# A change to a kernel

A Trainium2 kernel in raw Bass. Each change is traced through the code before it is run; then its result is given, and at the end why.

## The inputs

From the reference program:

~~~python
D_MODEL = 1024
BATCH = 1
SEQ = 512
DEPTH = 1
CHUNK = 64
MIX_WIDTH = D_MODEL
HEAD_DIM = 64
ATTN_WIDTH = MIX_WIDTH // 2
RWKV_WIDTH = MIX_WIDTH - ATTN_WIDTH
ATTN_Q_HEADS = ATTN_WIDTH // HEAD_DIM
ATTN_KV_HEADS = 2
ATTN_GROUP = ATTN_Q_HEADS // ATTN_KV_HEADS
WINDOW = 128
WINDOW_CHUNKS = WINDOW // CHUNK
ROPE_THETA = 10000.0
RWKV_HEADS = RWKV_WIDTH // HEAD_DIM
RWKV_N = HEAD_DIM
D_DECAY_LORA = 32
D_AAA_LORA = 32
D_GATE_LORA = 96
D_FF = 2816
NORM_EPS = 1e-5
RWKV_GN_EPS = 64e-5
MASK_VALUE = -1e30
Q_COLS = ATTN_Q_HEADS * HEAD_DIM
KV_COLS = ATTN_KV_HEADS * HEAD_DIM
ATTN_COLS = Q_COLS + 2 * KV_COLS
RWKV_R_END = RWKV_WIDTH
RWKV_K_END = 2 * RWKV_WIDTH
RWKV_V_END = 3 * RWKV_WIDTH
RWKV_W_END = RWKV_V_END + D_DECAY_LORA
RWKV_A_END = RWKV_W_END + D_AAA_LORA
RWKV_COLS = RWKV_A_END + D_GATE_LORA
IN_COLS = ATTN_COLS + RWKV_COLS
kernel_name = "hymba_swa_sink_rwkv7_macaron"
~~~

The reference program's inputs, by name, type and shape:

~~~text
x: float32 [1, 512, 1024]
ffn1_norm: float32 [1024]
ffn1_w_gate: float32 [1024, 2816]
ffn1_w_up: float32 [1024, 2816]
ffn1_w_down: float32 [2816, 1024]
mix_norm: float32 [1024]
w_in: float32 [1024, 2464]
attn_sinks: float32 [8]
rwkv_shift_mu: float32 [1696]
rwkv_w0: float32 [512]
rwkv_w2: float32 [32, 512]
rwkv_a0: float32 [512]
rwkv_a2: float32 [32, 512]
rwkv_g2: float32 [96, 512]
rwkv_k_k: float32 [512]
rwkv_k_a: float32 [512]
rwkv_r_k: float32 [8, 64]
rwkv_ln_w: float32 [512]
rwkv_ln_b: float32 [512]
w_out: float32 [1024, 1024]
ffn2_norm: float32 [1024]
ffn2_w_gate: float32 [1024, 2816]
ffn2_w_up: float32 [1024, 2816]
ffn2_w_down: float32 [2816, 1024]
final_norm: float32 [1024]
~~~

## The kernel

This version passes the check below. Parts that the changes do not touch are left out, as marked.

~~~python
from contextlib import ExitStack
import numpy as np
import concourse.bass as bass
from concourse import mybir
P = 128
D = 1024
T = 512
FF = 2816
HD = 64
NH = 8
KD = D // P
KF = FF // P
CH = 64
NC = T // CH
NP = 4
BLK = 16
NB = CH // BLK
IN_TILES = 20
UP_UNIT = KD * P
DOWN_UNIT = KF // 2 * P
NORM_EPS = 1e-5
GN_EPS = 64e-5
KAPPA = float(np.exp(-0.5))
SCALE = HD ** -0.5
NEG = -1e30
ALU = mybir.AluOpType
ACT = mybir.ActivationFunctionType
AX_X = mybir.AxisListType.X
F32 = mybir.dt.float32
F32R = mybir.dt.float32r
LORA, KT, RT, VT, AK, AV, QT = 0, 2, 6, 10, 14, 15, 16
G0, LW0, A0, KK0, D0, E0, BON0, X0 = 20, 24, 28, 32, 36, 40, 44, 48
ARENA = 52
# ... lines 34 to 38 left out
RSW = G0 + 2
# ... lines 40 to 42 left out
GATE_BANK = [4, 5, 6, 7]
CHUNKS = [2, 3, 4, 5, 6, 7, 0, 1]
SWAP_Q = [G0, G0 + 1, G0 + 3, G0]
PARAMS = {}
# ... lines 47 to 51 left out
NPARAM = _at
CONST = {}
# ... lines 54 to 58 left out
NCONST = _at
PHASES = [("up1", 2 * KF, UP_UNIT), ("down1", 2 * KD, DOWN_UNIT), ("win", IN_TILES, UP_UNIT),
          ("wout", KD, UP_UNIT), ("up2", 2 * KF, UP_UNIT), ("down2", 2 * KD, DOWN_UNIT)]
FIRST_UNIT = {}
# ... lines 63 to 66 left out
NRAW = 4
NHL = 2
RESID = {1: 0, 2: 2 * KD, 3: 3 * KD}
GAIN = ("g1", "gm", "g2")
def constants():
    c = np.zeros((P, NCONST), np.float32)
    def put(name, v):
        c[:, CONST[name][0]:CONST[name][0] + CONST[name][1]] = v
# ... lines 75 to 93 left out
def head_selection():
    return (np.arange(NH)[:, None] == np.arange(NH * HD)[None, :] // HD).astype(np.float32)
def build(nc, xT, w, params, sinks, w2, a2, g2, const, selection, blocks_dram, inv_dram, invt_dram, out):
    ctx = ExitStack()
    with ctx:
        def keep(name, shape, dt=F32):
            return ctx.enter_context(nc.sbuf_tensor(name, shape, dt))
        def sem(name):
            return ctx.enter_context(nc.semaphore(name))
# ... lines 103 to 107 left out
        def overlay(*layouts):
            made = []
            for n, layout in enumerate(layouts):
                scope = ExitStack()
                made += [(ctx if n == len(layouts) - 1 else scope).enter_context(nc.sbuf_tensor(*t)) for t in layout]
                if n < len(layouts) - 1:
                    scope.close()
            return made
# ... lines 116 to 126 left out
        ps = [ctx.enter_context(nc.psum_tensor(f"ps{i}", [P, T], F32)) for i in range(8)]
        def C(name, rows=P):
            a, n = CONST[name]
            return cst[0:rows, a:a + n]
        def par_col(name, i, lo=0, hi=P):
            return par[lo:hi, PARAMS[name][0] + i:PARAMS[name][0] + i + 1]
        def par_at(name, i):
            a, n = PARAMS[name]
            return par[:, a:a + n][:, i:i + 1] if isinstance(i, int) else par[:, bass.ds(i + a, 1)]
        def par_all(name):
            a, n = PARAMS[name]
            return par[:, a:a + n]
        def tiles(first, n=4):
            return arena[:, first:first + n, :]
        def by_chunk(first):
            return tiles(first).rearrange("q p (n c) -> q p n c", c=CH)
        AR = armain[:, 0:8, :].rearrange("q a b -> q (a b)").rearrange("q (p n c) -> q p n c", p=NP, n=NC)
        BK = armain[:, 8:16, :].rearrange("q a b -> q (a b)").rearrange("q (p n c) -> q p n c", p=NP, n=NC)
        OFF = side[:, 7:11, :].rearrange("q a b -> q (a b)").rearrange("q (m c) -> q m c", c=CH)
        QQ = side[:, 3:7, :].rearrange("q a b -> q (a b)").rearrange("q (m c) -> q m c", c=CH)
        UV = armain[:, 8:16, :].rearrange("q a b -> q (a b)").rearrange("q (n p c) -> q n p c", n=NC, p=NP)
        MM = tiles(M0, 16).rearrange("q a b -> q (a b)").rearrange("q (n e p c) -> q n e p c", n=NC, e=2, p=NP)
        BT = tiles(BT0, 8).rearrange("q a b -> q (a b)").rearrange("q (n p c) -> q n p c", n=NC, p=NP)
        def mats(first):
            return tiles(first).rearrange("q a b -> q (a b)").rearrange("q (m c) -> q m c", c=CH)
        AT = mats(LW0)
        TT = mats(TT0)
        DI, DIT = mats(DI0), mats(DIT0)
        Y = tiles(DI0)
        SC = side[:, 0:3, :].rearrange("q a b -> q (a b)").rearrange("q (h k) -> q h k", h=NH)
        PT1 = side[:, 3:5, :].rearrange("q a b -> q (a b)").rearrange("q (h k) -> q h k", h=NH)
        PT0 = side[:, 5:7, :].rearrange("q a b -> q (a b)").rearrange("q (h k) -> q h k", h=NH)
        AB = arena[:, X0, :].rearrange("q (e s t) -> q e s t", e=2, s=BLK)
        TB = arena[:, X0 + 1, :].rearrange("q (e t j) -> q e t j", e=2, t=BLK)
        TBT = arena[:, X0 + 2, :].rearrange("q (e j t) -> q e j t", e=2, j=BLK)
        PROD = arena[:, X0 + 3, :]
        RS = side[:, 7, 0:256].rearrange("q (p c) -> q p c", p=NP)
        ST = side[:, 8, :].rearrange("q (b p c) -> q b p c", b=2, p=NP)
        VA = arena[:, LORA + 1, :].rearrange("q (i c) -> q i c", c=P)
        VB = arena[:, AV, :].rearrange("q (i c) -> q i c", c=P)
        HALF = small[:, 0:32].rearrange("q (p n) -> q p n", p=NP)
        FAC = small[:, 32:64].rearrange("q (p n) -> q p n", p=NP)
        MX, NMX, DEN, ESK = (small[:, 64 + 8 * i:72 + 8 * i] for i in range(4))
        OMKA = small[:, 96:100]
        SINK = small[:, 104:112]
        KS, KR, KX = (small[:, 112 + 32 * i:144 + 32 * i] for i in range(3))
        MS, NR, NX = (small[:, 208 + 4 * i:212 + 4 * i] for i in range(3))
        GN_SQ = armain[:, 0:4, :]
        GD = arena[0:96, LORA, :]
        WD = arena[96:128, LORA, :]
        AD = arena[0:32, LORA + 1, :]
# ... lines 178 to 240 left out
        inv_out, inv_in = sem("inv_out"), sem("inv_in")
        s_done, s_kept = sem("s_done"), sem("s_kept")
        mx_ready = sem("mx_ready")
        e_ready = sem("e_ready")
        p_ready = sem("p_ready")
        pt_done = sem("pt_done")
        pt0_done = sem("pt0_done")
        pt_act, pt_dve = sem("pt_act"), sem("pt_dve")
        o_done, o_kept = sem("o_done"), sem("o_kept")
        off_ready = sem("off_ready")
# ... lines 251 to 253 left out
        g2_in = sem("g2_in")
        g_done, g_kept = sem("g_done"), sem("g_kept")
        r_done, r_kept = sem("r_done"), sem("r_kept")
        u_done, u_dve, u_act = sem("u_done"), sem("u_dve"), sem("u_act")
# ... lines 258 to 265 left out
        mix_lo_done = sem("mix_lo_done")
        def ge(eng, s, v):
            if not (isinstance(v, int) and v <= 0):
                eng.wait_ge(s, v)
        def units(name):
            return FIRST_UNIT[name], dict((n, k) for n, k, _ in PHASES)[name] // NRAW
        block = ctx.enter_context(nc.Block())
        @block.sync
        def _(sp):
            sp.dma_start(par[:, :], params).then_inc(par_ready, 16)
            def load(name, i, j):
                n = dict((a, c) for a, _, c in PHASES)[name]
                ge(sp, lo_done, FIRST_UNIT[name] + NRAW * i + j + 1 - NRAW)
                sp.dma_start(raw[:, j, 0:n], w[name][NRAW * i + j]).then_inc(raw_ready[j], 16)
            def load_all(name, first=0):
                with sp.Fori(first, units(name)[1]) as i:
                    for j in range(NRAW):
                        load(name, i, j)
# ... lines 284 to 315 left out
            def swap(n, src, dst):
                for a in range(4):
                    b = a ^ 1
                    sp.dma_start(arena[32 * a:32 * a + 32, dst, :],
                                 arena[32 * b:32 * b + 32, src, :]).then_inc(swap_in[n], 16)
# ... lines 321 to 354 left out
        def _(pool):
            own = [0]
            def link(ins):
                own[0] += 1
                ins.then_inc(rope_own, 1)
                pool.wait_ge(rope_own, own[0])
            def diff(t):
                pool.wait_ge(proj, t + 1)
                ge(pool, shifted, t - 1)
                d, p = arena[:, DIFF0 + t % 2, :], arena[:, t, :]
                link(nc.gpsimd.tensor_tensor(d[:, 1:T], p[:, 0:T - 1], p[:, 1:T], ALU.subtract))
                nc.gpsimd.tensor_scalar(d[:, 0:1], p[:, 0:1], -1.0, None, ALU.mult).then_inc(diffed, 1)
# ... lines 367 to 398 left out
            pool.wait_ge(z_kept, 12)
            pool.wait_ge(g_kept, 4)
            for c in range(4):
                ins = nc.gpsimd.tensor_scalar(arena[:, BON0 + c, :], arena[:, BON0 + c, :], par_col("ln_b", c), None, ALU.add)
# ... lines 403 to 408 left out
        def _(act):
            A = nc.scalar
            def split(name, i, j):
                n = dict((a, c) for a, _, c in PHASES)[name]
                u = FIRST_UNIT[name] + NRAW * i + j
                act.wait_ge(raw_ready[j], 16 * (FIRST_UNIT[name] // NRAW + i + 1))
                ge(act, w_used, u + 1 - NHL)
                A.activation(w_hi[:, j % NHL, 0:n], raw[:, j, 0:n], ACT.Copy).then_inc(hi_done, 1)
            def silu(fbase, f, slot):
                act.wait_ge(gate_done, fbase + f + 1)
                A.activation(sil[:, slot, :], sil[:, slot, :], ACT.Silu).then_inc(silu_done, 1)
            def hid_high(fbase, f, slot):
                act.wait_ge(hid_done, fbase + f + 1)
                A.activation(hid_hi[:, f, :], tmp[:, slot, :], ACT.Copy).then_inc(hid_hi_done, 1)
            def square(n, d, slot):
                if n == 0:
                    act.wait_ge(x_ready[d], 16)
                else:
                    act.wait_ge(resid_done, RESID[n] + d + 1)
                ge(act, acc_done, KD * n + d - 1)
                if n < 3:
                    A.activation(h_hi[:, d, :], x[:, d, :], ACT.Copy, scale=par_at(GAIN[n], d)).then_inc(h_hi_done, 1)
                first = isinstance(d, int) and d == 0
                A.activation(acc[:, :] if first else sil[:, slot, :], x[:, d, :], ACT.Square).then_inc(sq_done, 1)
            def root(n):
                act.wait_ge(ms_done, n + 1)
                A.activation(NR, MS, ACT.Sqrt).then_inc(ms_root, 1)
            def krt_copy(n, bank, dst):
                act.wait_ge(krt_done, n + 1)
                A.activation(arena[0:NH, dst, :], bank[0:NH, :], ACT.Copy).then_inc(krt_kept, 1)
            def ffn(n, up, down, fbase):
                def up_body(i):
                    first = isinstance(i, int) and i == 0
                    split(up, i, 0)
                    if first:
                        if n == 2:
                            square(2, KD - 2, 0)
                            square(2, KD - 1, 1)
                    else:
                        silu(fbase, 2 * i - 1, 1)
                    split(up, i, 1)
                    if first:
                        root(n)
                    else:
                        hid_high(fbase, 2 * i - 1, 1)
                    split(up, i, 2)
# ... lines 455 to 457 left out
                def down_body(i):
# ... lines 459 to 463 left out
                    if first:
                        hid_high(fbase, KF - 1, 1)
                    else:
                        square(n + 1, 2 * i - 1, 1)
                    split(down, i, 2)
# ... lines 469 to 506 left out
                    act.wait_ge(cum_ready, 1)
                    A.activation(tiles(E0), tiles(D0), ACT.Exp, scale=KAPPA).then_inc(exps, 1)
                    A.activation(tiles(LW0), tiles(LW0), ACT.Exp, scale=-KAPPA).then_inc(exps, 1)
                if t == 12:
                    A.activation(tiles(D0), tiles(D0), ACT.Exp, scale=-KAPPA).then_inc(exps, 1)
                    A.activation(FAC[:, :, 0:NC - 1], FAC[:, :, 0:NC - 1], ACT.Exp, scale=-KAPPA).then_inc(exps, 1)
            act.wait_ge(w_used, FIRST_UNIT["wout"])
            act.wait_ge(early_b, 1)
            act.wait_ge(early_a, 1)
            for half in range(2):
                ns = slice(NC // 2 * half, NC // 2 * (half + 1))
                A.activation(BK[:, :, ns, 0:CH], by_chunk(A0)[:, :, ns], ACT.Copy).then_inc(ops_act, 1)
                A.activation(AR[:, :, ns, 0:CH], by_chunk(KK0)[:, :, ns], ACT.Copy).then_inc(ops_act, 1)
            act.wait_ge(vt_done, 2)
            act.wait_ge(roped, 1)
            A.activation(VA[:, :, :], ps[0][:, :].rearrange("q (i c) -> q i c", c=P), ACT.Copy).then_inc(vt_kept, 1)
            A.activation(VB[0:CH, 0:3, :], ps[1][0:CH, 0:3 * P].rearrange("q (i c) -> q i c", c=P),
                         ACT.Copy).then_inc(vt_kept, 1)
            act.wait_ge(ops_dve, 4)
            act.wait_ge(rk_ready, 4)
            for m, n in enumerate(CHUNKS):
                act.wait_ge(bt_done, m + 1)
                A.activation(BT[:, n, :, :], ps[4 + m % 4][:, :].rearrange("q (p c) -> q p c", p=NP), ACT.Copy).then_inc(bt_kept, 1)
            act.wait_ge(mm_done, NC)
            for n in range(NC):
                act.wait_ge(v_done, n + 1)
                A.activation(UV[CH:P, n, :, :], ps[6 + n % 2][0:CH, :].rearrange("q (p c) -> q p c", p=NP),
                             ACT.Copy).then_inc(v_kept, 1)
            def gate_copy(c):
                act.wait_ge(g_done, c + 1)
                A.activation(arena[:, G0 + c, :], ps[GATE_BANK[c]][:, :], ACT.Copy).then_inc(g_kept, 1)
            def pt_copy(m):
                i, e = m // 2, m % 2
                act.wait_ge(pt_done, m + 1)
                A.activation(PT1[:, 4 * e:4 * e + 4, :], ps[5][:, :].rearrange("q (h c) -> q h c", h=4),
                             ACT.Copy).then_inc(pt_act, 1)
            def o_copy(m):
                i, e = m // 2, m % 2
                act.wait_ge(o_done, m + 1)
                r = CH * e
                A.activation(arena[r:r + CH, QT:QT + 4, P * i:P * i + P],
                             ps[7][r:r + CH, :].rearrange("q (p c) -> q p c", p=NP), ACT.Copy).then_inc(o_kept, 1)
            for n in range(NC):
                i, e = n // 2, n % 2
                k0 = CH if i == 0 else 0
                if n == 0:
                    act.wait_ge(tt_kept, 12)
                    gate_copy(0)
                    gate_copy(1)
                act.wait_ge(u_done, n + 1)
                A.activation(UV[0:CH, n, :, CH:P], ps[2][0:CH, 0:NP * CH].rearrange("q (p c) -> q p c", p=NP),
                             ACT.Copy).then_inc(u_act, 1)
                if n == 0:
                    gate_copy(2)
                    gate_copy(3)
                if n:
                    pt_copy(n - 1)
                    o_copy(n - 1)
                act.wait_ge(mx_ready, 2 * n + 2)
                for h in range(4 * e, 4 * e + 4):
                    A.activation(SC[:, h, k0:192], SC[:, h, k0:192], ACT.Exp, bias=NMX[:, h:h + 1],
                                 accum_out=DEN[:, h:h + 1])
                A.activation(ESK[:, 4 * e:4 * e + 4], ESK[:, 4 * e:4 * e + 4], ACT.Exp).then_inc(e_ready, 1)
                act.wait_ge(y_done, n + 1)
                A.activation(Y[:, :, CH * n:CH * n + CH], ps[4][:, 0:NP * CH].rearrange("q (p c) -> q p c", p=NP),
                             ACT.Copy).then_inc(y_kept, 1)
            pt_copy(NC - 1)
            act.wait_ge(pt0_done, NC - 2)
            split("wout", 0, 0)
            o_copy(NC - 1)
            def mix_high(k):
                src = arena[:, QT + k, :] if k < 4 else arena[:, DI0 + k - 4, :]
                A.activation(mix_hi[:, k, :], src, ACT.Copy).then_inc(mix_hi_done, 1)
            act.wait_ge(y_done, NC)
            act.wait_ge(o_kept, NC)
            for k in range(4):
                mix_high(k)
            split("wout", 0, 1)
            act.wait_ge(gn_kept, 4)
            A.activation(GN_SQ, Y, ACT.Square).then_inc(gn_sq, 1)
            act.wait_ge(ks_ready, 2)
            A.activation(KR, KS, ACT.Sqrt).then_inc(ks_root, 1)
            split("wout", 0, 2)
            krt_copy(1, ps[3], KRT1)
            split("wout", 0, 3)
            for k in range(4, KD):
                act.wait_ge(mix_ready, k - 3)
                mix_high(k)
            split("wout", 1, 0)
            for j in range(1, NRAW):
                split("wout", 1, j)
                square(2, 2 * j - 2, 0)
                square(2, 2 * j - 1, 1)
            ffn(2, "up2", "down2", KF)
            square(3, KD - 1, 1)
            root(3)
        @block.vector
        def _(dve):
            V = nc.vector
            own = [0]
            def link(ins):
                own[0] += 1
                ins.then_inc(dve_own, 1)
                dve.wait_ge(dve_own, own[0])
            def low(name, i, j):
                n = dict((a, c) for a, _, c in PHASES)[name]
                dve.wait_ge(hi_done, FIRST_UNIT[name] + NRAW * i + j + 1)
                V.tensor_tensor(w_lo[:, j % NHL, 0:n], raw[:, j, 0:n], w_hi[:, j % NHL, 0:n].bitcast(F32),
                                ALU.subtract).then_inc(lo_done, 1)
            def hidden(fbase, f, slot):
                dve.wait_ge(w_used, FIRST_UNIT["up1" if fbase == 0 else "up2"] + 2 * f + 2)
                ge(dve, hid_lo_done, fbase + f - 1)
                V.tensor_tensor(tmp[:, slot, :], ps[2 * slot + 1][:, :], rs[:, :], ALU.mult).then_inc(up_done, 1)
                dve.wait_ge(up_done, fbase + f + 1)
                dve.wait_ge(silu_done, fbase + f + 1)
                V.tensor_tensor(tmp[:, slot, :], tmp[:, slot, :], sil[:, slot, :], ALU.mult).then_inc(hid_done, 1)
            def gate(fbase, f, slot):
                dve.wait_ge(w_used, FIRST_UNIT["up1" if fbase == 0 else "up2"] + 2 * f + 1)
                ge(dve, hid_done, fbase + f - 1)
                V.tensor_tensor(sil[:, slot, :], ps[2 * slot][:, :], rs[:, :], ALU.mult).then_inc(gate_done, 1)
            def hid_low(fbase, f, slot):
                dve.wait_ge(hid_hi_done, fbase + f + 1)
                V.tensor_tensor(hid_lo[:, f, :], tmp[:, slot, :], hid_hi[:, f, :].bitcast(F32),
                                ALU.subtract).then_inc(hid_lo_done, 1)
            def residual(name, used, d, bank, scale):
                dve.wait_ge(w_used, FIRST_UNIT[name] + used)
                V.scalar_tensor_tensor(x[:, d, :], ps[bank][:, :], scale, x[:, d, :], ALU.mult, ALU.add).then_inc(resid_done, 1)
            def add_square(n, d, slot):
                dve.wait_ge(sq_done, KD * n + d + 1)
                if isinstance(d, int) and d == 0:
                    V.tensor_copy(small[:, 100:101], acc[:, 0:1]).then_inc(acc_done, 1)
                else:
                    dve.wait_ge(acc_done, KD * n + d)
                    V.tensor_tensor(acc[:, :], acc[:, :], sil[:, slot, :], ALU.add).then_inc(acc_done, 1)
            def inverse_root(y, xx, t, done):
                link(V.reciprocal(y, y))
                link(V.tensor_tensor(t, xx, y, ALU.mult))
                link(V.scalar_tensor_tensor(t, t, -0.5, y, ALU.mult, ALU.mult))
                V.scalar_tensor_tensor(y, t, 1.5, y, ALU.add, ALU.mult).then_inc(done, 1)
            def norm(n):
                dve.wait_ge(sum_done, n + 1)
                V.tensor_scalar(MS, ps[7][:, 0:T // P], 1.0 / D, NORM_EPS, ALU.mult, ALU.add).then_inc(ms_done, 1)
                dve.wait_ge(ms_done, n + 1)
                dve.wait_ge(ms_root, n + 1)
                inverse_root(NR, MS, NX, root_done)
            def factor(n, dst):
                dve.wait_ge(factor_done, n + 1)
                link(V.tensor_copy(dst, ps[7][:, :]))
            def h_low(n, d):
                dve.wait_ge(h_hi_done, KD * n + d + 1)
                V.scalar_tensor_tensor(h_lo[:, d, :], x[:, d, :], par_at(GAIN[n], d), h_hi[:, d, :].bitcast(F32),
                                       ALU.mult, ALU.subtract).then_inc(h_lo_done, 1)
            def wout_residual(u):
                for e in range(2):
                    residual("wout", u + 1, 2 * (u % NRAW) + e, 4 + 2 * (u % 2) + e, 1.0)
                if u >= NRAW:
                    for e in range(2):
                        h_low(2, 2 * (u - NRAW) + e)
                        add_square(2, 2 * (u - NRAW) + e, e)
            def ffn(n, up, down, fbase):
                def up_body(i):
                    first = isinstance(i, int) and i == 0
                    low(up, i, 0)
                    if first:
                        if n == 2:
                            wout_residual(KD - 1)
                    else:
                        hidden(fbase, 2 * i - 1, 1)
                    low(up, i, 1)
                    if first:
                        norm(n)
                    else:
                        hid_low(fbase, 2 * i - 1, 1)
                    low(up, i, 2)
                    if first:
                        factor(n, rs[:, :])
                    gate(fbase, 2 * i, 0)
                    hidden(fbase, 2 * i, 0)
                    low(up, i, 3)
                    gate(fbase, 2 * i + 1, 1)
                    hid_low(fbase, 2 * i, 0)
                def down_body(i):
                    first = isinstance(i, int) and i == 0
                    low(down, i, 0)
                    if first:
                        hidden(fbase, KF - 1, 1)
                    else:
                        residual(down, 4 * i, 2 * i - 1, 5, 0.5)
                        if n == 0:
                            h_low(1, 2 * i - 1)
                    low(down, i, 1)
                    if first:
                        hid_low(fbase, KF - 1, 1)
                    else:
                        add_square(n + 1, 2 * i - 1, 1)
                    low(down, i, 2)
# ... lines 703 to 718 left out
            def shift(t):
                dve.wait_ge(diffed, t + 1)
                p = arena[:, t, :]
                V.scalar_tensor_tensor(p, arena[:, DIFF0 + t % 2, :], par_col("mu", t), p, ALU.mult,
                                       ALU.add).then_inc(shifted, 1)
            def keep_proj(t):
                dve.wait_ge(w_used, FIRST_UNIT["win"] + t + 1)
                V.tensor_tensor(arena[:, t, :], ps[t % 4][:, :], arena[:, RSW, :], ALU.mult).then_inc(proj, 1)
            def substitute(first, last):
                for t in range(first, last):
                    prod = PROD[:, 0:2 * t * t].rearrange("q (e j s) -> q e j s", e=2, j=t)
                    link(V.tensor_tensor(prod, TB[:, :, 0:t, 0:t].rearrange("q e s j -> q e j s"),
                                         AB[:, :, 0:t, t].unsqueeze(2).to_broadcast([P, 2, t, t]), ALU.mult))
                    link(V.tensor_reduce(TB[:, :, t, 0:t], prod, AX_X, ALU.add))
# ... lines 733 to 802 left out
                    substitute(8, 12)
                if t == 19:
                    substitute(12, BLK)
                    V.tensor_copy(TBT, TB.rearrange("q e t j -> q e j t")).then_inc(inv_ready, 1)
            keep_proj(IN_TILES - 1)
            dve.wait_ge(w_used, FIRST_UNIT["wout"])
            dve.wait_ge(exps, 3)
            dve.wait_ge(shifted, 14)
            for half in range(2):
                ns = slice(NC // 2 * half, NC // 2 * (half + 1))
                V.tensor_tensor(BK[:, :, ns, CH:P], by_chunk(KT)[:, :, ns], by_chunk(E0)[:, :, ns], ALU.mult).then_inc(ops_dve, 1)
                V.tensor_tensor(AR[:, :, ns, CH:P], by_chunk(RT)[:, :, ns], by_chunk(D0)[:, :, ns], ALU.mult).then_inc(ops_dve, 1)
                for c in (2 * half, 2 * half + 1):
                    dve.wait_ge(z_done, 12 + c + 1)
                    V.tensor_tensor(arena[:, BON0 + c, :], ps[4 + c][:, :], arena[:, VT + c, :], ALU.mult).then_inc(z_kept, 1)
            dve.wait_ge(ops_act, 4)
            dve.wait_ge(ops_dve, 4)
            for m, n in enumerate(CHUNKS):
                if m == 4:
                    dve.wait_ge(at_kept, 4)
                    V.tensor_tensor(OFF, AT, C("offblock").unsqueeze(1).to_broadcast([P, 32, CH]), ALU.mult).then_inc(off_ready, 1)
                    dve.wait_ge(off_ready, 1)
                dve.wait_ge(mm_done, m + 1)
                for e in range(2):
                    V.tensor_tensor(MM[:, n, e, :, :], ps[2 * (m % 2) + e][:, :].rearrange("q (p c) -> q p c", p=NP),
                                    C("mmask").unsqueeze(1).to_broadcast([P, NP, P]), ALU.mult).then_inc(mm_kept, 1)
            for g in range(4):
                dve.wait_ge(q_done, g + 1)
                V.tensor_copy(QQ[:, 8 * g:8 * g + 8, :], ps[g][:, :].rearrange("q (m c) -> q m c", c=CH)).then_inc(q_kept, 1)
            for k in range(4, 4 * NB):
                g = k % 4
                dve.wait_ge(tt_done, k - 3)
                V.tensor_tensor(TT[:, 8 * g:8 * g + 8, :], ps[k % 6][:, :].rearrange("q (m c) -> q m c", c=CH),
                                DIT[:, 8 * g:8 * g + 8, :], ALU.add).then_inc(tt_kept, 1)
            def normalize(m):
                hs = slice(NP * (m % 2), NP * (m % 2) + NP)
                k0 = CH if m < 2 else 0
                dve.wait_ge(e_ready, m + 1)
                link(V.tensor_tensor(DEN[:, hs], DEN[:, hs], ESK[:, hs], ALU.add))
                link(V.reciprocal(DEN[:, hs], DEN[:, hs]))
                V.tensor_tensor(SC[:, hs, k0:192], SC[:, hs, k0:192],
                                DEN[:, hs].unsqueeze(2).to_broadcast([P, NP, 192 - k0]), ALU.mult).then_inc(p_ready, 1)
            def pt0_copy(m):
                if m >= 2:
                    dve.wait_ge(pt0_done, m - 1)
                    V.tensor_copy(PT0[0:CH, NP * (m % 2):NP * (m % 2) + NP, :],
                                  ps[6][0:CH, :].rearrange("q (h c) -> q h c", h=NP)).then_inc(pt_dve, 1)
            for n in range(NC):
                e = n % 2
                if n:
                    normalize(n - 1)
                dve.wait_ge(r_done, n + 1)
                V.tensor_copy(RS, ps[0][:, 0:NP * CH].rearrange("q (p c) -> q p c", p=NP)).then_inc(r_kept, 1)
                dve.wait_ge(u_done, n + 1)
                V.tensor_copy(UV[0:CH, n, :, 0:CH], ps[1][0:CH, 0:NP * CH].rearrange("q (p c) -> q p c", p=NP)).then_inc(u_dve, 1)
                if n:
                    pt0_copy(n - 1)
                if n < NC - 1:
                    dve.wait_ge(st_done, n + 1)
                    delta = ps[3][:, 0:NP * CH].rearrange("q (p c) -> q p c", p=NP)
                    new = ST[:, (n + 1) % 2]
                    if n:
                        link(V.tensor_tensor(new, delta, ST[:, n % 2], ALU.add))
                        delta = new
                    else:
                        dve.wait_ge(exps, 4)
                    V.tensor_tensor(new, delta, FAC[:, :, n:n + 1].to_broadcast([P, NP, CH]), ALU.mult).then_inc(st_kept, 1)
                hs = slice(NP * e, NP * e + NP)
                k0 = CH if n < 2 else 0
                for b in range(2):
                    dve.wait_ge(s_done, 2 * n + b + 1)
                    V.scalar_tensor_tensor(SC[:, NP * e + 2 * b:NP * e + 2 * b + 2, k0:192],
                                           ps[5 + b][:, 0:384].rearrange("q (h k) -> q h k", h=2)[:, :, k0:192], SCALE,
                                           C("winmask")[:, k0:192].unsqueeze(1).to_broadcast([P, 2, 192 - k0]),
                                           ALU.mult, ALU.add).then_inc(s_kept, 1)
                dve.wait_ge(s_kept, 2 * n + 2)
                link(V.tensor_reduce(MX[:, hs], SC[:, hs, k0:192], AX_X, ALU.max))
                link(V.tensor_tensor(MX[:, hs], MX[:, hs], SINK[:, hs], ALU.max))
                V.tensor_scalar(NMX[:, hs], MX[:, hs], -1.0, None, ALU.mult).then_inc(mx_ready, 1)
                V.tensor_tensor(ESK[:, hs], SINK[:, hs], MX[:, hs], ALU.subtract).then_inc(mx_ready, 1)
            normalize(NC - 1)
            pt0_copy(NC - 1)
            def mix_low(k):
                dve.wait_ge(mix_hi_done, k + 1)
                src = arena[:, QT + k, :] if k < 4 else arena[:, DI0 + k - 4, :]
                V.tensor_tensor(mix_lo[:, k, :], src, mix_hi[:, k, :].bitcast(F32), ALU.subtract).then_inc(mix_lo_done, 1)
            dve.wait_ge(o_done, NC)
            low("wout", 0, 0)
            for c in range(4):
                dve.wait_ge(gn_done, c + 1)
                V.scalar_tensor_tensor(arena[:, DI0 + c, :], ps[c][:, :], -1.0 / HD, arena[:, DI0 + c, :],
                                       ALU.mult, ALU.add).then_inc(gn_kept, 1)
            for k in range(4):
                mix_low(k)
            dve.wait_ge(ks_done, 2)
            V.tensor_scalar(KS, ps[0][:, 0:32], 1.0 / HD, GN_EPS, ALU.mult, ALU.add).then_inc(ks_ready, 1)
            low("wout", 0, 1)
            dve.wait_ge(ks_ready, 2)
            dve.wait_ge(ks_root, 2)
            inverse_root(KR, KS, KX, kr_ready)
            low("wout", 0, 2)
            wout_residual(0)
            low("wout", 0, 3)
            wout_residual(1)
            for c in range(4):
                y = arena[:, DI0 + c, :]
                dve.wait_ge(gn_done, 4 + c + 1)
                link(V.tensor_tensor(y, y, ps[c][:, :], ALU.mult))
                dve.wait_ge(tail_ready, 4)
                link(V.tensor_tensor(y, y, arena[:, G0 + c, :], ALU.mult))
                V.tensor_tensor(y, y, arena[:, BON0 + c, :], ALU.add).then_inc(mix_ready, 1)
            for k in range(4, KD):
                mix_low(k)
            low("wout", 1, 0)
            wout_residual(2)
            wout_residual(3)
            for j in range(1, NRAW):
                low("wout", 1, j)
                wout_residual(NRAW + j - 1)
            ffn(2, "up2", "down2", KF)
            residual("down2", 2 * KD, KD - 1, 5, 0.5)
            add_square(3, KD - 1, 1)
            norm(3)
            dve.wait_ge(factor_done, 4)
            for k in range(KD):
                V.scalar_tensor_tensor(x[:, k, :], x[:, k, :], par_col("gf", k), ps[7][:, :], ALU.mult, ALU.mult).then_inc(y_ready, 1)
        @block.tensor
        def _(pe):
            M = nc.tensor
            def product(bank, j, cols, hi, lo, start, stop):
                whi, wlo = w_hi[:, j % NHL, cols:cols + P], w_lo[:, j % NHL, cols:cols + P]
                M.matmul(ps[bank][:, :], whi, hi, start=start, stop=False)
                M.matmul(ps[bank][:, :], whi, lo, start=False, stop=False)
                return M.matmul(ps[bank][:, :], wlo, hi, start=False, stop=stop)
            def unit(name, i, j, bank, hi, lo, k0, nk, last_k, h_base=None):
                pe.wait_ge(lo_done, FIRST_UNIT[name] + NRAW * i + j + 1)
                for k in range(nk):
                    if h_base is not None:
                        pe.wait_ge(h_lo_done, h_base + k + 1)
                    ins = product(bank, j, k * P, hi[:, k0 + k, :], lo[:, k0 + k, :], k0 + k == 0, k0 + k == last_k)
                ins.then_inc(w_used, 1)
            def norm_sum(n):
                pe.wait_ge(acc_done, KD * (n + 1))
                if n == 0:
                    pe.wait_ge(const_ready, 32)
                for i in range(T // P):
                    ins = M.matmul(ps[7][:, i:i + 1], acc[:, P * i:P * i + P], C("ones")[:, 0:1], start=True, stop=True)
                ins.then_inc(sum_done, 1)
            def norm_factor(n):
                pe.wait_ge(root_done, n + 1)
                for i in range(T // P):
                    ins = M.matmul(ps[7][:, P * i:P * i + P], NR[:, i:i + 1].to_broadcast([P, P]), C("ident"),
                                   start=True, stop=True)
                ins.then_inc(factor_done, 1)
            def ffn(n, up, down, fbase):
                def up_body(i):
                    for j in range(NRAW):
                        if j % 2 == 0:
                            ge(pe, up_done, fbase + 2 * i + j // 2 - 1)
                        first = isinstance(i, int) and i == 0 and j == 0
                        unit(up, i, j, j, h_hi, h_lo, 0, KD, KD - 1, KD * n if first else None)
                        if first:
                            norm_sum(n)
                        if isinstance(i, int) and j == 1:
                            norm_factor(n)
                def down_body(i):
                    for j in range(NRAW):
                        if isinstance(i, int) and j < 2:
                            pe.wait_ge(hid_lo_done, fbase + KF // 2 * (j + 1))
                        if j % 2 == 0:
                            ge(pe, resid_done, RESID[n + 1] + 2 * i + j // 2 - 1)
                        unit(down, i, j, 4 + j // 2, hid_hi, hid_lo, KF // 2 * (j % 2), KF // 2, KF - 1)
                up_body(0)
# ... lines 976 to 981 left out
            def win_unit(i, j):
                ge(pe, proj, NRAW * i + j - 3)
                first = isinstance(i, int) and i == 0 and j == 0
                unit("win", i, j, j, h_hi, h_lo, 0, KD, KD - 1, KD if first else None)
                if first:
                    norm_sum(1)
                if isinstance(i, int) and (i, j) == (0, 1):
                    norm_factor(1)
            def win_body(i):
                for j in range(NRAW):
                    win_unit(i, j)
            def head_sums(src, bank):
                for i in range(T // P):
                    for p in range(NP):
                        c = NH * i + 2 * p
                        ins = M.matmul(ps[bank][:, c:c + 2], src[:, p, P * i:P * i + P], C("headones")[:, 0:P:CH],
                                       start=True, stop=True)
                ins.then_inc(ks_done, 1)
            def heads_first(bank):
                for i in range(T // P):
                    ins = M.transpose(ps[bank][0:NH, P * i:P * i + P], KR[:, NH * i:NH * i + NH], C("ident"))
                ins.then_inc(krt_done, 1)
            def spread_heads(bank, select, values, done):
                for p in range(NP):
                    M.matmul(ps[bank + p][:, :], arena[0:NH, select, P * p:P * p + P], arena[0:NH, values, :],
                             start=True, stop=True).then_inc(done, 1)
# ... lines 1008 to 1031 left out
            def triangles(g):
                for n in (2 * g, 2 * g + 1):
                    for p in range(NP):
                        for e in range(2):
                            r, m = CH * e, (n % 2 * NP + p) * CH
                            ins = M.matmul(ps[4 + g][r:r + CH, m:m + CH], arena[r:r + CH, A0 + p, CH * n:CH * n + CH],
                                           arena[r:r + CH, KK0 + p, CH * n:CH * n + CH], start=True, stop=True)
                ins.then_inc(at_done, 1)
# ... lines 1040 to 1061 left out
            for m, n in enumerate(CHUNKS):
                if m in (0, 2):
                    pe.wait_ge(ops_act, 2 if m == 0 else 4)
                    pe.wait_ge(ops_dve, 2 if m == 0 else 4)
                ge(pe, mm_kept, 2 * (m - 1))
                for p in range(NP):
                    for e in range(2):
                        r = CH * e
                        ins = M.matmul(ps[2 * (m % 2) + e][:, p * P:p * P + P], BK[r:r + CH, p, n, :],
                                       AR[r:r + CH, p, n, :], start=True, stop=True)
                ins.then_inc(mm_done, 1)
                if m < 4:
                    pe.wait_ge(z_kept, 9 + m)
                ge(pe, bt_kept, m - 3)
                for p in range(NP):
                    ins = M.transpose(ps[4 + m % 4][:, p * P:p * P + P], BK[:, p, n, :], C("ident"))
                ins.then_inc(bt_done, 1)
            pe.wait_ge(off_ready, 1)
            pe.wait_ge(inv_in, 16 * 4 * NB)
            def by_matrix(bank, g, lhs, rhs, done):
                for m in range(8 * g, 8 * g + 8):
                    for e in range(2):
                        r = CH * e
                        ins = M.matmul(ps[bank][r:r + CH, m % 8 * CH:m % 8 * CH + CH], lhs[r:r + CH, m, :], rhs[r:r + CH, m, :],
                                       start=True, stop=True)
                ins.then_inc(done, 1)
            for k in range(4 * NB):
                g = k % 4
                if k < 4:
                    pe.wait_ge(mm_kept, 2 * NC - 2 + k // 2 * 2)
                if k == 1:
                    pe.wait_ge(bt_kept, NC)
                if 6 <= k < 10:
                    pe.wait_ge(q_kept, k - 5)
                if k >= 10:
                    pe.wait_ge(tt_kept, k - 9)
                if k < 4:
                    by_matrix(k, g, OFF, DI, q_done)
                else:
                    pe.wait_ge(q_kept, g + 1)
                    if k >= 8:
                        pe.wait_ge(tt_kept, k - 7)
                    by_matrix(k % 6, g, QQ, DIT if k < 8 else TT, tt_done)
                if k % 2:
                    n = k // 2
                    ge(pe, v_kept, n - 1)
                    for p in range(NP):
                        ins = M.transpose(ps[6 + n % 2][0:CH, p * P:p * P + P], arena[:, VT + p, CH * n:CH * n + CH], C("ident"))
                    ins.then_inc(v_done, 1)
            def scores(m):
                i, r = m // 2, CH * (m % 2)
                k0 = CH if i == 0 else 0
                ge(pe, pt_act, m)
                ge(pe, pt_dve, m - 2)
                for b in range(2):
                    for p in (2 * b, 2 * b + 1):
                        c = p % 2 * 192
                        ins = M.matmul(ps[5 + b][:, c + k0:c + 192], arena[r:r + CH, QT + p, P * i:P * i + P],
                                       arena[r:r + CH, AK, P * i - CH + k0:P * i + P], start=True, stop=True)
                    ins.then_inc(s_done, 1)
            def transpose_own(m):
                pe.wait_ge(p_ready, m + 1)
                for p in range(NP):
                    ins = M.transpose(ps[5][:, p * P:p * P + P], SC[:, NP * (m % 2) + p, CH:192], C("ident"))
                ins.then_inc(pt_done, 1)
            def transpose_before(m):
                if m >= 2:
                    for p in range(NP):
                        ins = M.transpose(ps[6][0:CH, p * P:p * P + P], SC[:, NP * (m % 2) + p, 0:CH], C("ident"))
                    ins.then_inc(pt0_done, 1)
            def attend(m):
                i, e = m // 2, m % 2
                pe.wait_ge(pt_act, m + 1)
                ge(pe, pt_dve, m - 1)
                ge(pe, o_kept, m)
                for p in range(NP):
                    o = ps[7][CH * e:CH * e + CH, p * P:p * P + P]
                    ins = M.matmul(o, VA[:, i, CH * e:CH * e + CH], PT1[:, NP * e + p, :], start=True, stop=i == 0)
                    if i:
                        ins = M.matmul(o, VB[0:CH, i - 1, CH * e:CH * e + CH], PT0[0:CH, NP * e + p, :],
                                       start=False, stop=True)
                ins.then_inc(o_done, 1)
            def quadrants():
                return [(p, e, CH * e) for p in range(NP) for e in range(2)]
            def gate(c):
                M.matmul(ps[GATE_BANK[c]][:, :], g2_t[:, c * P:c * P + P], GD, start=True, stop=True).then_inc(g_done, 1)
            pe.wait_ge(g2_in, 16)
            pe.wait_ge(tt_kept, 8)
            gate(0)
            gate(1)
            pe.wait_ge(v_kept, NC)
            pe.wait_ge(zeroed, 3)
            pe.wait_ge(roped, 5)
            pe.wait_ge(tt_kept, 12)
            for n in range(NC):
                ge(pe, r_kept, n)
                for p, e, r in quadrants():
                    ins = M.matmul(ps[0][r:r + CH, p * CH:p * CH + CH], MM[:, n, e, p, 0:CH], UV[:, n, p, r:r + CH],
                                   start=p == 0, stop=n == 0 and p == NP - 1)
                if n:
                    pe.wait_ge(st_kept, n)
                    for p, e, r in quadrants():
                        ins = M.matmul(ps[0][r:r + CH, p * CH:p * CH + CH], AR[r:r + CH, p, n, 0:CH], ST[r:r + CH, n % 2, p, :],
                                       start=False, stop=p == NP - 1)
                ins.then_inc(r_done, 1)
                if n:
                    transpose_own(n - 1)
                else:
                    gate(2)
                pe.wait_ge(r_kept, n + 1)
                for p, e, r in quadrants():
                    ins = M.matmul(ps[1 + e][0:CH, p * CH:p * CH + CH], TT[r:r + CH, n * NP + p, :], RS[r:r + CH, p, :],
                                   start=True, stop=True)
                ins.then_inc(u_done, 1)
                if n:
                    transpose_before(n - 1)
                else:
                    gate(3)
                pe.wait_ge(u_dve, n + 1)
                pe.wait_ge(u_act, n + 1)
                if n < NC - 1:
                    for p, e, r in quadrants():
                        ins = M.matmul(ps[3][r:r + CH, p * CH:p * CH + CH], BT[:, n, p, r:r + CH], UV[:, n, p, r:r + CH],
                                       start=True, stop=True)
                    ins.then_inc(st_done, 1)
                if n == 0:
                    pe.wait_ge(g_kept, 4)
                scores(n)
                if n:
                    attend(n - 1)
                ge(pe, y_kept, n)
                for p, e, r in quadrants():
                    o = ps[4][r:r + CH, p * CH:p * CH + CH]
                    ins = M.matmul(o, UV[:, n, p, r:r + CH], MM[:, n, e, p, CH:P], start=True, stop=n == 0)
                    if n:
                        ins = M.matmul(o, ST[r:r + CH, n % 2, p, :], AR[r:r + CH, p, n, CH:P], start=False, stop=True)
                ins.then_inc(y_done, 1)
            transpose_own(NC - 1)
            transpose_before(NC - 1)
            attend(NC - 1)
            def wout_unit(u):
                half = u // NRAW
                pe.wait_ge(lo_done, FIRST_UNIT["wout"] + u + 1)
                if u >= 2:
                    pe.wait_ge(resid_done, KD + 2 * (u - 1))
                for e in range(2):
                    for k in range(4):
                        ins = product(4 + 2 * (u % 2) + e, u, (4 * e + k) * P, mix_hi[:, 4 * half + k, :],
                                      mix_lo[:, 4 * half + k, :], k == 0, k == 3)
                ins.then_inc(w_used, 1)
            pe.wait_ge(y_kept, NC)
            for c in range(4):
                M.matmul(ps[c][:, :], C("headones"), arena[:, DI0 + c, :], start=True, stop=True).then_inc(gn_done, 1)
            pe.wait_ge(gn_sq, 1)
            head_sums(GN_SQ, 0)
            pe.wait_ge(mix_lo_done, 4)
            wout_unit(0)
            pe.wait_ge(kr_ready, 2)
            heads_first(3)
            wout_unit(1)
            pe.wait_ge(krt_kept, 2)
            pe.wait_ge(select_in, 32)
            spread_heads(0, SELECT1, KRT1, gn_done)
            for u in range(2, NRAW):
                wout_unit(u)
            pe.wait_ge(mix_lo_done, KD)
            for u in range(NRAW, 2 * NRAW):
                wout_unit(u)
            ffn(2, "up2", "down2", KF)
            norm_sum(3)
            norm_factor(3)
def unit_layout(wt, nk):
    k, n = wt.shape
    return np.ascontiguousarray(
        wt.reshape(k // (nk * P), nk, P, n // P, P).transpose(3, 0, 2, 1, 4).reshape(-1, P, nk * P))
def columns(v):
    return v.reshape(-1, P).T
def kernel(**inputs):
    import concourse.bacc as _bacc
    from concourse.bass_utils import run_bass_kernel_spmd as _run
    g = {k: np.asarray(v) for k, v in inputs.items()}
    nq, nkv = NH * HD, 2 * HD
    r0 = nq + 2 * nkv
    w_in, w_out = g["w_in"], g["w_out"]
    heads = np.arange(NH).reshape(2, NP).T.ravel()
    q_cols = (heads[:, None] * HD + np.arange(HD)[None, :]).ravel()
    lo = r0 + 3 * nq
    rw = np.concatenate([np.arange(lo + 64, lo + 160), np.arange(lo, lo + 32), np.arange(lo + 32, lo + 64),
                         np.arange(lo + 64, lo + 160), np.arange(r0 + nq, r0 + 2 * nq), np.arange(r0, r0 + nq),
# ... lines 1251 to 1253 left out
    def up_units(a, b):
        return np.ascontiguousarray(np.stack([unit_layout(a, KD), unit_layout(b, KD)], 1).reshape(2 * KF, P, UP_UNIT))
# ... lines 1256 to 1269 left out
    d = {n: nc.dram_tensor(n, a.shape, F32, kind="ExternalInput").ap() for n, a in arrays.items()}
    out = nc.dram_tensor("out", (P, KD, T), F32, kind="ExternalOutput").ap()
    scratch = [nc.dram_tensor(n, (P, 2, BLK, BLK), F32, kind="Internal").ap() for n in ("blocks", "inverses", "inverses_t")]
# ... lines 1273 to 1277 left out
~~~

## The check

Each version is built for the chip and then run in the instruction-level simulator with its race detector on. The run must end, and the outputs must be finite and agree with the reference within bounds. A version can fail by a data race, a semaphore race, a deadlock, NaN or inf, wrong values, a read of memory that it has not written, or a refusal by the build. The simulator fills memory that was never written with NaN and refuses most reads of bytes that still belong to an earlier tile. The race detector takes semaphore waits and drains, with what follows from them, as order. Queue order serves between TensorE's matmuls and transposes, except in the row-tile case below; on another engine it does not order a compute instruction's write after an earlier compute instruction's read, whatever the distance. It also counts as data races, when nothing orders them, two engines on one PSUM bank and 32-partition quadrant, reads included; two matmuls from different row tiles of one tiling mode into one bank and quadrant; and two Pool instructions in which different Q7 cores both read or both write the same 16 partitions, the cores being counted from each operand's start partition. A wait on an engine's compute instruction covers its earlier compute instructions. Most reads of SBUF or PSUM bytes last written under another tensor's name are refused, padding included.

## Change 1, to the kernel above

~~~diff
--- before.py
+++ after.py
@@ -553,15 +553,14 @@
                     act.wait_ge(tt_kept, 12)
                     gate_copy(0)
                     gate_copy(1)
+                if n < 2:
+                    gate_copy(2 + n)
                 act.wait_ge(u_done, n + 1)
                 A.activation(UV[0:CH, n, :, CH:P], ps[2][0:CH, 0:NP * CH].rearrange("q (p c) -> q p c", p=NP),
                              ACT.Copy).then_inc(u_act, 1)
-                if n == 0:
-                    gate_copy(2)
-                    gate_copy(3)
-                if n:
-                    pt_copy(n - 1)
-                    o_copy(n - 1)
+                if n >= 2:
+                    pt_copy(n - 2)
+                    o_copy(n - 2)
                 act.wait_ge(mx_ready, 2 * n + 2)
                 for h in range(4 * e, 4 * e + 4):
                     A.activation(SC[:, h, k0:192], SC[:, h, k0:192], ACT.Exp, bias=NMX[:, h:h + 1],
@@ -570,6 +569,8 @@
                 act.wait_ge(y_done, n + 1)
                 A.activation(Y[:, :, CH * n:CH * n + CH], ps[4][:, 0:NP * CH].rearrange("q (p c) -> q p c", p=NP),
                              ACT.Copy).then_inc(y_kept, 1)
+            pt_copy(NC - 2)
+            o_copy(NC - 2)
             pt_copy(NC - 1)
             act.wait_ge(pt0_done, NC - 2)
             split("wout", 0, 0)
@@ -849,14 +850,14 @@
                                   ps[6][0:CH, :].rearrange("q (h c) -> q h c", h=NP)).then_inc(pt_dve, 1)
             for n in range(NC):
                 e = n % 2
-                if n:
-                    normalize(n - 1)
                 dve.wait_ge(r_done, n + 1)
                 V.tensor_copy(RS, ps[0][:, 0:NP * CH].rearrange("q (p c) -> q p c", p=NP)).then_inc(r_kept, 1)
                 dve.wait_ge(u_done, n + 1)
                 V.tensor_copy(UV[0:CH, n, :, 0:CH], ps[1][0:CH, 0:NP * CH].rearrange("q (p c) -> q p c", p=NP)).then_inc(u_dve, 1)
                 if n:
-                    pt0_copy(n - 1)
+                    normalize(n - 1)
+                if n >= 2:
+                    pt0_copy(n - 2)
                 if n < NC - 1:
                     dve.wait_ge(st_done, n + 1)
                     delta = ps[3][:, 0:NP * CH].rearrange("q (p c) -> q p c", p=NP)
@@ -881,6 +882,7 @@
                 V.tensor_scalar(NMX[:, hs], MX[:, hs], -1.0, None, ALU.mult).then_inc(mx_ready, 1)
                 V.tensor_tensor(ESK[:, hs], SINK[:, hs], MX[:, hs], ALU.subtract).then_inc(mx_ready, 1)
             normalize(NC - 1)
+            pt0_copy(NC - 2)
             pt0_copy(NC - 1)
             def mix_low(k):
                 dve.wait_ge(mix_hi_done, k + 1)
@@ -1111,8 +1113,9 @@
             def scores(m):
                 i, r = m // 2, CH * (m % 2)
                 k0 = CH if i == 0 else 0
-                ge(pe, pt_act, m)
-                ge(pe, pt_dve, m - 2)
+                ge(pe, pt_act, m - 1)
+                ge(pe, pt_dve, m - 3)
+                ge(pe, s_kept, 2 * m)
                 for b in range(2):
                     for p in (2 * b, 2 * b + 1):
                         c = p % 2 * 192
@@ -1164,19 +1167,17 @@
                         ins = M.matmul(ps[0][r:r + CH, p * CH:p * CH + CH], AR[r:r + CH, p, n, 0:CH], ST[r:r + CH, n % 2, p, :],
                                        start=False, stop=p == NP - 1)
                 ins.then_inc(r_done, 1)
-                if n:
-                    transpose_own(n - 1)
+                if n >= 2:
+                    transpose_own(n - 2)
                 else:
-                    gate(2)
+                    gate(2 + n)
                 pe.wait_ge(r_kept, n + 1)
                 for p, e, r in quadrants():
                     ins = M.matmul(ps[1 + e][0:CH, p * CH:p * CH + CH], TT[r:r + CH, n * NP + p, :], RS[r:r + CH, p, :],
                                    start=True, stop=True)
                 ins.then_inc(u_done, 1)
-                if n:
-                    transpose_before(n - 1)
-                else:
-                    gate(3)
+                if n >= 2:
+                    transpose_before(n - 2)
                 pe.wait_ge(u_dve, n + 1)
                 pe.wait_ge(u_act, n + 1)
                 if n < NC - 1:
@@ -1184,11 +1185,11 @@
                         ins = M.matmul(ps[3][r:r + CH, p * CH:p * CH + CH], BT[:, n, p, r:r + CH], UV[:, n, p, r:r + CH],
                                        start=True, stop=True)
                     ins.then_inc(st_done, 1)
-                if n == 0:
-                    pe.wait_ge(g_kept, 4)
+                if n < 2:
+                    pe.wait_ge(g_kept, 3 + n)
                 scores(n)
-                if n:
-                    attend(n - 1)
+                if n >= 2:
+                    attend(n - 2)
                 ge(pe, y_kept, n)
                 for p, e, r in quadrants():
                     o = ps[4][r:r + CH, p * CH:p * CH + CH]
@@ -1196,9 +1197,13 @@
                     if n:
                         ins = M.matmul(o, ST[r:r + CH, n % 2, p, :], AR[r:r + CH, p, n, CH:P], start=False, stop=True)
                 ins.then_inc(y_done, 1)
-            transpose_own(NC - 1)
-            transpose_before(NC - 1)
-            attend(NC - 1)
+            for m in (NC - 2, NC - 1):
+                if m == NC - 1:
+                    pe.wait_ge(pt_act, m)
+                    pe.wait_ge(pt_dve, m - 2)
+                transpose_own(m)
+                transpose_before(m)
+                attend(m)
             def wout_unit(u):
                 half = u // NRAW
                 pe.wait_ge(lo_done, FIRST_UNIT["wout"] + u + 1)
~~~

### Trace

1. The hunks, in order.
 - ACT loop, top: `gate_copy(2 + n)` runs for n < 2 before the `UV` copy; `pt_copy` and `o_copy` take n - 2 (ps[5], ps[7], `PT1`, `arena[QT..]`).
 - ACT after the loop: `pt_copy(NC - 2)` and `o_copy(NC - 2)` are added.
 - DVE loop: `normalize(n - 1)` moves behind the `UV` copy; `pt0_copy` takes n - 2 (ps[6], `PT0`).
 - DVE after the loop: `pt0_copy(NC - 2)` is added.
 - `scores(m)`: waits become pt_act >= m - 1, pt_dve >= m - 3, s_kept >= 2m (ps[5], ps[6]).
 - PE loop: `transpose_own`, `transpose_before` and `attend` take n - 2; `gate(2 + n)` runs for n < 2; the g_kept wait is 3 + n.
 - PE tail: a loop over m = 6, 7 with extra pt_act and pt_dve waits.

2. Gates. At n = 0 PE issues `gate(2)` into ps[6], at n = 1 `gate(3)` into ps[7]. ACT copies them under g_done 3 and 4, each before its u_done wait, while PE issues each gate before its own u_done. `scores(0)` writes ps[5] and ps[6] after g_kept 3, so gate banks 4, 5 and 6 are evacuated. The first ps[7] matmul of `attend(0)` comes at n = 2, after g_kept 4. The earlier ps[6]/ps[7] V transposes are closed by `pe.wait_ge(v_kept, NC)` for gate 2 and gate 3. This closes.

3. Is there a deadlock? Trip n = 4: PE needs p_ready 3, from `normalize(2)` in DVE trip 3, which needs e_ready 3 from ACT trip 2. `scores(4)` needs pt_act 3, that is `pt_copy(2)`, which ACT runs in trip 4 after u_act; its pt_done 3 was raised earlier in PE trip 4. pt_dve 1 comes from `pt0_copy(2)` in DVE trip 4, after r_kept, u_dve and `normalize(3)`, which needs e_ready 4 from ACT trip 3. ACT's `o_copy(2)` needs o_done 3 from `attend(2)`, issued behind `scores(4)`, whose waits are already met. In the tail, m = 7 needs pt_act 7 and pt_dve 5, given by `pt_copy(6)` and `pt0_copy(6)`. No cycle is found.

4. Is an `SC` half overwritten before its late transposes? In trip n DVE writes half n % 2 only after s_done 2n + 1. PE raises that after `transpose_own(n - 2)` and `transpose_before(n - 2)` of the same trip, and a wait on PE covers its earlier instructions. `transpose_own(n - 2)` itself waits for p_ready n - 1, the finished normalization. The `SC` halves are safe.

5. `PT1` and `PT0`: `pt_copy(m)` overwrites the half that `attend(m - 2)` read. For m = 2, pt_done 3 is raised in PE trip 4, after `attend(0)` in trip 2. `pt0_copy(m)` waits for a pt0_done count that is likewise later than that attend. Safe.

6. Bank ps[5], shared by scores b = 0 and `transpose_own`. Who orders `transpose_own(n - 2)` after DVE's read of `scores(n - 1)`? The old code had `transpose_own(n - 1)` wait for p_ready n, and `normalize(n - 1)` stood in DVE trip n, behind all the reads of trip n - 1. Now the wait is p_ready n - 1, raised by `normalize(n - 2)` in DVE trip n - 1. That stands before the trip's `dve.wait_ge(s_done, 2 * n + b + 1)` and the read of `ps[5 + b]`.

7. First instance with numbers. PE trip 1 runs `scores(1)`: ps[5] gets its scores and s_done becomes 3, then ps[6] and 4. PE continues with the y matmuls of trip 1 in ps[4], needing y_kept 1, then trip 2: `ge(pe, r_kept, n)` is r_kept 2, then `pe.wait_ge(st_kept, n)` is st_kept 2, then `transpose_own(0)` with p_ready 1. DVE trip 1 is: RS copy (r_kept 2), `UV` copy, `normalize(0)` (p_ready 1), state update (st_kept 2), and only then the score reads (s_kept 3, 4). All three waits are satisfied ahead of the reads.

8. Could another wait close it indirectly? y_kept 1 comes from ACT trip 0. u_act 2 is ACT's trip 1 `UV` copy, before its mx_ready 4. g_kept 4 is also early in ACT trip 1. `scores(1)` waits for s_kept 2, which covers trip 0 only. The added `ge(pe, s_kept, 2 * m)` for m = 2 needs s_kept 4, but stands in `scores(2)`, behind `transpose_own(0)`. `pe.wait_ge(r_kept, n + 1)` would imply the reads, but also stands behind it. So nothing orders DVE's `scalar_tensor_tensor` read of ps[5] before PE's write of ps[5].

9. The Trainium skill's PSUM page says two engines on one bank and quadrant at once collide and must be kept apart by semaphores. PE writes all 128 partitions of the bank here while DVE may read them; the old contents could also be replaced by transposed probabilities. The pair is unordered from n = 2 on, every trip.

10. ps[6]: inside the loop `transpose_before(n - 2)` follows r_kept n + 1, raised by DVE after the reads of trip n - 1, so it is ordered. In the tail, m = 6 has only p_ready 7, from `normalize(6)` in DVE trip 7 before the `scores(7)` reads. Both `transpose_own(6)` on ps[5] and `transpose_before(6)` on ps[6] are open there too.

11. Weighing: gates, `SC`, `PT1`, `PT0` and the wait counts close, and no deadlock is found. The left-out ffn and body lines do not bear on this loop. The missing order on ps[5] at n = 2 is present on every schedule as far as semaphores go, and comes before the tail fault. Even if timing puts the read first, the detector goes by waits, so the forecast is a data race between PE's transpose and DVE's score read.

Verdict before the run: it fails with a data race (chance of passing: 4 in 100).

### Result

The version failed with a data race.

~~~text
PsumBankConflict: PSUM bank conflict (core 0): PE WRITE(ps5) and the earlier DVE READ(ps5) both use PSUM bank 5, partitions 0-31, and nothing orders them: the earlier instruction is DVE instruction #378 and engine PE is only synchronized with DVE instructions through #377.
Prior Instruction I-1888 : DVE TensorScalarPtr wait:S[s_done]>=3 out=[dt.float32@side_set+832:[[5632, 128], [192, 2], [1, 128]]] in=[dt.float32@ps5_set+64:[[512, 128], [192, 2], [1, 128]], 0.125, dt.float32@cst_set+2240:[[2372, 128], [0, 2], [1, 128]]] op0=AluOpType.mult reverse0=False op1=AluOpType.add reverse1=False apply_transpose=False is_tensor_scalar_addr=False is_scalar_tensor_tensor=True is_tensor_tensor_scan=False negate_second_output=False  update:S[s_kept]++1
Current Instruction I-4222 :  PE Matmult wait:S[p_ready]>=1 out=[dt.float32@ps5_set:[[512, 128], [1, 128]]] in=[dt.float32@cst_set+1536:[[2372, 128], [1, 128]], dt.float32@side_set+64:[[5632, 128], [1, 128]]] start_tensor_calc=True stop_tensor_calc=True is_transpose=True tile_size=(128, 128) tile_position=(0, 0) 
~~~

## Trying a fix

Step 7 found it. Current I-4222 is `transpose_own(0)` writing ps5, waiting only for p_ready 1; prior I-1888, DVE #378, reads `scores(1)` after s_done 3 and raises s_kept 3. PE knows DVE through #377. Steps 7 and 10 need s_kept 4 and 16 before these transposes.

~~~diff
--- before.py
+++ after.py
@@ -1125,4 +1125,5 @@
             def transpose_own(m):
                 pe.wait_ge(p_ready, m + 1)
+                pe.wait_ge(s_kept, min(2 * m + 4, 2 * NC))
                 for p in range(NP):
                     ins = M.transpose(ps[5][:, p * P:p * P + P], SC[:, NP * (m % 2) + p, CH:192], C("ident"))
~~~

Trip n passes m = n - 2, so the wait is s_kept 2n, exactly the reads of `scores(n - 1)`, already issued in PE trip n - 1; DVE reaches them without anything from PE trip n. The tail waits for 16, which also covers `transpose_before(6)` on ps[6]. No cycle appears. The remaining risk is a left-out line that leaned on the old order of gates or transposes. Chance of passing: 88 in 100.

The patched version passed the check.

The pass confirms the cure: every `transpose_own` into ps[5] now follows the score reads, and the tail's count of 16 closes ps[6] as well. The patched version was not run on a chip. The lag of two trips stays. Given up is the chance to start `transpose_own` after the ps[5] read alone: the even count asks for the ps[6] read too. Inside the loop ps[5] needs only the odd count, which is 3 rather than 4 for `transpose_own(0)`, since `r_kept` n + 1 already orders `transpose_before`; the full 16 is needed at m = 6. At m = 7 the wait adds nothing, since `p_ready` 8 already covers it. No other printed place needs mending.

## Why change 1 failed

The Trainium skill's PSUM page gives the rule: semaphores must keep two engines from accessing one bank and quadrant at the same time, reads included. Before the change, `transpose_own(n - 1)` waited for `normalize(n - 1)` at the head of DVE trip n, behind every score read of trip n - 1. A wait on the reads themselves restores that cover; a wait on a later DVE instruction, such as the one that raises `r_kept` n + 1, would order the pair too.

A chip is exposed too: the page reports that colliding readers mostly get wrong data and that `PSUM_COLLISION` is raised. Whether the accesses overlap in time there was not run.

The trace in hindsight. Steps 6 to 8 decided it and hold: step 6 saw that the kept wait counts a normalization that precedes the read, step 7 recounted trips 1 and 2, and step 8 excluded an indirect order.

The message does not show the tail fault of step 10; the code supports it, and no run tested it alone. The patched version closes it with the wait at m = 6, behind which `transpose_before(6)` also stands. Its pass agrees with steps 2 to 5 on gates, deadlock, `SC`, `PT1` and `PT0`.

To carry over. When a pipeline stage is delayed by a trip, check whether the waits it keeps still cover the other engines' last reads and writes of a PSUM bank it shares, since an older count may now be raised before them.
